# A change to a kernel

A Trainium2 kernel in raw Bass. Each change is traced through the code before it is run; then its result is given, and at the end why.

## The inputs

From the reference program:

~~~python
D_MODEL = 1024
BATCH = 1
SEQ = 512
DEPTH = 2
GRID_W = 64
CTX_LEN = 256
N_MIXERS = 2
N_FNET_LAYERS = (DEPTH + 1) // 2
N_RWKV_LAYERS = DEPTH // 2
N_VRES_LAYERS = N_RWKV_LAYERS - 1
FNET_GROUPS = 4
FNET_GROUP_DIM = D_MODEL // FNET_GROUPS
HEAD_SIZE = 64
N_HEADS = D_MODEL // HEAD_SIZE
D_DECAY_LORA = 64
D_AAA_LORA = 64
D_MV_LORA = 32
D_GATE_LORA = 128
N_DIRS = 2
N_EXPERTS = 16
D_EXPERT = 1024
CAPACITY_FACTOR = 2
NORM_EPS = 1e-6
LNX_EPS = 64e-5
CHUNK = 128
D_MIX = D_MODEL
GMLP_HEADS = 4
GMLP_HEAD_DIM = 64
GMLP_W = GMLP_HEADS * GMLP_HEAD_DIM
SSD_HEADS = 6
SSD_HEAD_DIM = 64
SSD_W = SSD_HEADS * SSD_HEAD_DIM
SSD_GROUPS = 2
SSD_STATE = 64
SSD_CONV = 4
SSD_XBC = SSD_W + 2 * SSD_GROUPS * SSD_STATE
MLA_HEADS = 6
MLA_NOPE = 64
MLA_ROPE = 32
MLA_V = 64
MLA_W = MLA_HEADS * MLA_V
MLA_Q_RANK = 384
MLA_KV_RANK = 256
ROPE_BASE = 10000.0
D_FF = 4 * D_MODEL
EPS = 1e-6
IN_WIDTHS = (2 * GMLP_W, SSD_W, SSD_XBC, SSD_HEADS, MLA_Q_RANK, MLA_KV_RANK, MLA_ROPE)
def setup_inputs(seed=0):
    out = dict(first_inputs(seed))
    for name, value in second_inputs(seed + 1).items():
        if name != "x":
            out[name + "_2"] = value
    return out
def setup_inputs(seed=0):
    import zlib
    import numpy as np
    out = dict(_drawn_inputs(seed))
    spreads = {}
    factors = {'ada_b': 3.055,
     'fnet_bo': 8.0,
     'rw_w1': 3.51,
     'rw_w2': 3.481,
     'rw_lnx_b': 8.0,
     'gmlp_v_norm_g_2': 8.0,
     'gmlp_b_s_2': 8.0,
     'ssd_conv_b_2': 2.832,
     'ssd_norm_g_2': 4.084,
     'mla_q_norm_g_2': 8.0,
     'mla_kv_norm_g_2': 8.0,
     'final_norm_g_2': 2.816}
    for name, (base, spread) in spreads.items():
        noise = np.random.default_rng([zlib.crc32(name.encode()), seed]).standard_normal(out[name].shape)
        drawn = base * np.exp(spread * noise) if base else spread * noise
        out[name] = __import__('jax').numpy.asarray(drawn.astype(out[name].dtype))
    for name, factor in factors.items():
        out[name] = (out[name] * factor).astype(out[name].dtype)
    return out
~~~

## The kernel

This version passes the check below. Parts that the changes do not touch are left out, as marked.

~~~python
import math
from contextlib import ExitStack
import numpy as np
import concourse.bass as bass
from concourse import mybir
F32 = mybir.dt.float32
F32R = mybir.dt.float32r
ALU = mybir.AluOpType
ACT = mybir.ActivationFunctionType
AX = mybir.AxisListType.X
P = 128
D = 1024
KT = D // P
TX, TC = 512, 256
TA = TX + TC
SEGS = ((0, TX), (TX, TC))
XSEG = ((0, TX),)
# ... lines 18 to 31 left out
def vec_layout():
    off, at = 0, {}
# ... lines 34 to 38 left out
        at[name] = off
# ... lines 40 to 42 left out
def weight_plan(a):
# ... lines 44 to 51 left out
    def moe(i):
# ... lines 53 to 119 left out
def build(nc, a, out, table):
    marks = {}
    ctx = ExitStack()
    with ctx:
# ... lines 124 to 143 left out
        small = sb("small", [P, 256])
        gsc = small[:, 80:144].rearrange("p (l n k c) -> p l n k c", l=2, n=2, c=2)
        SCRW = 22900
        scr, scr_r = both("scr", [P, SCRW])
# ... lines 148 to 150 left out
        def S(off, *dims, of=scr):
            n = int(np.prod(dims))
            assert off + n <= SCRW, (off, dims)
            t = of[:, off:off + n]
            if len(dims) == 2:
                return t.rearrange("p (a b) -> p a b", b=dims[1])
            if len(dims) == 3:
                return t.rearrange("p (a b c) -> p a b c", b=dims[1], c=dims[2])
            if len(dims) == 4:
                return t.rearrange("p (a b c d) -> p a b c d", b=dims[1], c=dims[2], d=dims[3])
            return t
# ... lines 162 to 186 left out
        tensor_done, vector_done, scalar_done, pool_done = (sems[e] for e in "TVAG")
# ... lines 188 to 190 left out
        def did(e, ins, name=None, by=1):
            count[e] += by
            if name is not None:
                assert name not in marks, name
                marks[name] = (e, count[e])
        def at(step):
            e, v = table.get(step, ("T", 1)) if not table else table[step]
            return sems[e], v
        def later(eng, step):
            e, v = table.get(step, ("T", 1)) if not table else table[step]
            fresh = waited.get((eng.engine, e), 0) < v
            if fresh:
                waited[eng.engine, e] = v
            return fresh
# ... lines 205 to 218 left out
        def bank(pe, key):
            while nbank[0] % 8 in pinned:
                nbank[0] += 1
            b = nbank[0] % 8
            nbank[0] += 1
            if owner[b] is not None:
                if later(pe, "free." + owner[b]):
                    pe.wait_ge(*at("free." + owner[b]))
            owner[b] = key
            marks["bank." + key] = ("bank", b)
            return ps[:, b, :]
# ... lines 230 to 240 left out
        def weight(pe, name, of=ring):
# ... lines 242 to 311 left out
        V, A_, T_, G_ = "V", "A", "T", "G"
        def col(name, i):
            return vec[:, VEC[name] + i:VEC[name] + i + 1]
        NEXT = {"moe0": "n1", "post": "m1", "moe1": "n20", "wout0": "n30", "mlp0": "n21", "wout1": "n31", "mlp1": "end"}
        EARLY = ["m0"] + list(NEXT.values()) if STOP is None else list(NEXT.values())[:-1]
        def residual_scalar(act, tag, segs, norm, tiles=range(KT)):
            w = sum(s[1] for s in segs)
            if norm in SQUARES:
                for m in tiles:
                    if later(act, f"{tag}.x{m}"):
                        act.wait_ge(*at(f"{tag}.x{m}"))
                    for n, sq in enumerate(SQUARES[norm]):
                        scale = col("final_g", m) if n else 1.0
                        did(A_, act.activation(sq[:, m, :], X[:, m, 0:w], ACT.Square, scale=scale).then_inc(scalar_done, 1))
                    marks[f"{norm}.sq{m}"] = (A_, count[A_])
                    if norm in HIGH:
                        if later(act, f"{norm}.u{m}"):
                            act.wait_ge(*at(f"{norm}.u{m}"))
                        did(A_, act.activation(HHI[:, m, :], H[:, m, 0:TX], ACT.Copy).then_inc(scalar_done, 1), f"{HIGH[norm]}hh{m}")
                        if m == 4:
                            high_weights(act, int(norm[2]), 0)
                        if m == 5:
                            high_weights(act, int(norm[2]), 1)
                return
            for m in tiles if norm in EARLY else ():
                if later(act, f"{tag}.x{m}"):
                    act.wait_ge(*at(f"{tag}.x{m}"))
                did(A_, act.activation(H[:, m, 0:w], X[:, m, 0:w], ACT.Square).then_inc(scalar_done, 1), f"{norm}.sq{m}")
# ... lines 340 to 359 left out
        def root_scalar(act, tag, segs):
            rs = small_rs
            for s0, sn in segs:
                t = tile(act, f"{tag}.ss{s0}")
                did(A_, act.activation(rs[:, s0:s0 + sn], t[:, 0:sn], ACT.Sqrt if tag in ADA_OF else ACT.Abs_reciprocal_sqrt, bias=eps[:, 0:1], scale=1.0 / D).then_inc(scalar_done, 1), f"free.{tag}.ss{s0}")
        def shift_scalar(act, tag, segs, behind=None):
# ... lines 366 to 396 left out
        def low_vector(dve, norm, m):
# ... lines 398 to 400 left out
            did(V, dve.tensor_tensor(H_r[:, m, 0:TX], H[:, m, 0:TX], HHI[:, m, :].bitcast(F32), ALU.subtract).then_inc(vector_done, 1), f"{t0}hl{m}")
# ... lines 402 to 412 left out
        def mean_vector(dve, norm, to, tmp=None):
            t = tile(dve, f"{norm}.ss0")
            if norm == "n20":
                did(V, dve.tensor_scalar(tmp, t, 1.0 / D, EPS, ALU.mult, ALU.add).then_inc(vector_done, 1), f"free.{norm}.ss0")
                t = tile(dve, f"{norm}.ss1")
                did(V, dve.tensor_scalar(to, t, 1.0 / D, None, ALU.mult).then_inc(vector_done, 1), f"free.{norm}.ss1")
                dve.wait_ge(*own(dve, V))
                did(V, dve.scalar_tensor_tensor(to, tmp, EPS, to, ALU.mult, ALU.add).then_inc(vector_done, 1))
            else:
                did(V, dve.tensor_scalar(to, t, 1.0 / D, EPS, ALU.mult, ALU.add).then_inc(vector_done, 1), f"free.{norm}.ss0")
# ... lines 423 to 475 left out
        def ada_tensor(pe, b, last=False):
# ... lines 477 to 481 left out
        def ada_copy(act, b):
# ... lines 483 to 486 left out
            did(A_, act.activation(AP_[:, b % 2, :], t[:, 0:256], ACT.Copy).then_inc(scalar_done, 1), f"adc.{b}")
        def ada_bias(act, b):
# ... lines 489 to 492 left out
            for j in range(2):
                did(A_, act.activation(ada[:, layer, m + j, :], t[:, 256 + 2 * j:258 + 2 * j], ACT.Identity,
                                       bias=col("ada_b", 48 * layer + m + j)).then_inc(scalar_done, 1))
            marks[f"adb.{b}"] = marks[f"free.ad.{b}"] = (A_, count[A_])
        def ada_scalar(act, b, last=False):
# ... lines 498 to 512 left out
        def linear_tensor(pe, tag, wname, rhs, segs, ready, mtiles=8, kt=KT, between=None, behind=None):
# ... lines 514 to 529 left out
        def residual_vector(dve, tag, segs, gate=None, norm=None, tiles=range(KT), scale=None):
            w = sum(s[1] for s in segs)
            if gate is not None:
                gate_vector(dve, *gate)
            if norm in ADA_OF and norm in SQUARES:
                gain_vector(dve, *ADA_OF[norm])
                t = tile(dve, f"rb{ADA_OF[norm][0]}")
                did(V, dve.tensor_copy(RB, t[0:NE, 0:2]).then_inc(vector_done, 1), f"free.rb{ADA_OF[norm][0]}")
            for m in tiles:
                for i, (s0, sn) in enumerate(segs):
                    t = tile(dve, f"{tag}.{m}.{s0}")
                    x = X[:, m, s0:s0 + sn]
                    if scale is not None:
                        dve.wait_ge(*own(dve, V))
                        did(V, dve.tensor_tensor(scale[1], t, scale[0], ALU.mult).then_inc(vector_done, 1), f"free.{tag}.{m}.{s0}")
                        dve.wait_ge(*own(dve, V))
                        did(V, dve.tensor_tensor(x, scale[1], x, ALU.add).then_inc(vector_done, 1))
                        continue
                    if gate is None:
                        ins = dve.tensor_tensor(x, t[:, 0:sn], x, ALU.add)
                    else:
                        ins = dve.scalar_tensor_tensor(x, t[:, 0:sn], ada[:, gate[0], 24 * gate[1] + 16 + m, i:i + 1], x, ALU.mult, ALU.add)
                    did(V, ins.then_inc(vector_done, 1), f"free.{tag}.{m}.{s0}")
                marks[f"{tag}.x{m}"] = (V, count[V])
                if norm in SQUARES:
                    scaled_vector(dve, norm, m)
                    if norm in HIGH and m == 6:
                        low_weights(dve, int(norm[2]), 0)
                    if norm in HIGH and m:
                        low_vector(dve, norm, m - 1)
                if norm in EARLY and m >= 2:
                    norm_sum(dve, norm, m - 1, w)
            if KT - 1 in tiles and norm in HIGH:
                low_vector(dve, norm, KT - 1)
            if norm in EARLY and KT - 1 in tiles:
                norm_sum(dve, norm, KT - 1, w)
# ... lines 566 to 569 left out
        def fnet_tensor(pe):
# ... lines 571 to 584 left out
            for s0, sn, tts in ((TX, TC, (4, 5)), (0, TX, (0, 1, 2, 3))):
                def table_of(n, cs):
                    return DFT_T[:, n, cs * TX:cs * TX + TX] if s0 == 0 else DFT_TC[:, n, cs * TC:cs * TC + TC]
# ... lines 588 to 592 left out
                for n, tt in enumerate(tts):
                    ins = pe.matmul(b[:, 0:sn], ZH[:, tt, :], table_of(n, 0), start=n == 0, stop=n == len(tts) - 1)
                did(T_, ins.then_inc(tensor_done, 1), f"fh.{s0}")
                for g in range(4):
                    b = bank(pe, f"f2.{g}.{s0}")
                    for cs in range(2):
                        for n, tt in enumerate(tts):
# ... lines 600 to 605 left out
            linear_tensor(pe, "fo", "fwo", lambda k, s0, sn: H[:, k, s0:s0 + sn], SEGS, lambda k: f"fy.{k}",
                          between=lambda n: ada_tensor(pe, ADA_FO[0] + n), behind=lambda k: router_part(pe, 0, k))
        def fnet_scalar(act):
            if later(act, "fz"):
                act.wait_ge(*at("fz"))
            for tt in range(6):
                for gg in range(2):
                    if gg:
                        t = tile(act, f"f1.{tt}.{gg}").rearrange("p (g c) -> p g c", c=256)
                        for lo, hi in ((0, P), (P + 1, 2 * P)):
                            did(A_, act.activation(Z[:, tt, 2:4, lo:hi], t[:, :, lo:hi], ACT.Copy).then_inc(scalar_done, 1))
                        did(A_, act.activation(ZH[:, tt, 64:P].rearrange("p (g c) -> p g c", c=32)[:, :, 0:1], t[:, :, P:P + 1],
                                               ACT.Copy).then_inc(scalar_done, 1), f"free.f1.{tt}.{gg}")
                    if (2 * tt + gg) % 3 < 2:
                        ada_scalar(act, ADA_F1[0] + (2 * tt + gg) // 3 * 2 + (2 * tt + gg) % 3)
            for s0, sn in (SEGS[1], SEGS[0]):
                y = YH[1 if s0 else 0]
                t = tile(act, f"fh.{s0}")
                did(A_, act.activation(y, t[:, 0:sn], ACT.Copy).then_inc(scalar_done, 1), f"free.fh.{s0}")
                for g in range(4):
                    if g % 2:
                        t = tile(act, f"f2.{g}.{s0}")
                        did(A_, act.activation(H[:, 2 * g + 1, s0 + 1:s0 + sn], t[:, sn - 1:0:-1], ACT.Copy).then_inc(scalar_done, 1))
                        did(A_, act.activation(H[:, 2 * g + 1, s0:s0 + 1], t[:, 0:1], ACT.Copy).then_inc(scalar_done, 1))
                        did(A_, act.activation(H[:, 2 * g, s0:s0 + sn], t[:, 0:sn], ACT.Copy).then_inc(scalar_done, 1), f"free.f2.{g}.{s0}")
                        act.wait_ge(*own(act, A_))
                        did(A_, act.activation(H[0:1, 2 * g + 1, s0:s0 + sn], y[32 * g:32 * g + 1, :], ACT.Copy).then_inc(scalar_done, 1))
# ... lines 633 to 635 left out
            for n in range(4):
                residual_scalar(act, "fo", SEGS, "m0", (2 * n, 2 * n + 1))
                ada_scalar(act, ADA_FO[0] + n)
        def fnet_vector(dve):
# ... lines 640 to 648 left out
            for s0, sn in (SEGS[1], SEGS[0]):
# ... lines 650 to 664 left out
            for k in range(KT):
                for i, (s0, sn) in enumerate(SEGS):
                    did(V, dve.tensor_scalar(X[:, k, s0:s0 + sn], X[:, k, s0:s0 + sn], fb[:, k, i:i + 1], None, ALU.add).then_inc(vector_done, 1))
            dve.wait_ge(*own(dve, V))
            residual_vector(dve, "fo", SEGS, (0, 0), "m0")
        HT = S(0, 6, D)
# ... lines 671 to 677 stand in the diff
            if j in (3, 7):
                return H_r[:, 0:4, TX:TA] if j == 3 else H_r[:, 4:8, TX:TA]
            if j in (4, 5):
                t = ring_r[:, place["yh"][0], 1024 * (j - 4):1024 * (j - 3)]
            else:
                t = S(4096 if j == 0 else 5120, D, of=scr_r)
# ... lines 684 to 686 left out
        def gated_high(act, j):
# ... lines 688 to 694 left out
            if j == 7:
                steps.append("ux1.15")
            for step in steps:
                if later(act, step):
# ... lines 699 to 704 stand in the diff
            did(V, dve.scalar_tensor_tensor(quarters(YSX_r[:, j, :]), quarters(YSX[:, j, :]), GC[:, j:j + 1], YHI(j).bitcast(F32),
                                            ALU.mult, ALU.subtract).then_inc(vector_done, 1), f"yl.{j}")
        HDC = S(18432, 256)
        HIC = S(18688, 2, P)
        GM = S(19200, 6, 256)
        GM_r = S(19200, 6, 256, of=scr_r)
        HTL = S(0, 6, D, of=scr_r)
        HTH = [[S(10240 + D * tt if tt < 4 else 16384 + D * (tt - 4), D, of=scr_r) for tt in range(6)],
               [S(14336 + D * tt, D, of=scr_r) for tt in range(4)]]
# ... lines 714 to 718 left out
        HIX = S(22208, 4, P)
        MX = S(22720, 8)
        M8 = scr[0:NE, 22728:22736]
        RANK = scr[0:NE, 19200 + TA:19200 + 2 * TA]
# ... lines 723 to 729 stand in the diff
            return H[:, :, :].rearrange("p k t -> p (k t)")[:, 3072 * q:3072 * q + 3072].rearrange(
                "p (k e c) -> p k e c", k=KT, c=96)
        def moe_segs(i):
            return SEGS if i == 0 else XSEG
        FACTOR = 1.0
        z_banks = {}
        RSC, RB = small[:, 144:150], small[0:NE, 152:154]
        LZ = scr[0:NE, 19200 + TA:19200 + 2 * TA]
        def router_begin(pe, i):
# ... lines 739 to 745 left out
            for s0, sn in moe_segs(i):
                z_banks[i, s0] = bank(pe, f"z{i}.{s0}")
                pinned.add((nbank[0] - 1) % 8)
        def router_part(pe, i, k):
# ... lines 750 to 752 left out
            for s0, sn in moe_segs(i):
# ... lines 754 to 778 left out
        def router_scalar(act, i):
# ... lines 780 to 782 left out
            root_scalar(act, f"m{i}", moe_segs(i))
# ... lines 784 to 786 left out
            did(A_, act.activation(RSC[:, 0:ntt], t[:, 0:ntt], ACT.Copy, scale=FACTOR).then_inc(scalar_done, 1), f"free.rc{i}")
            act.wait_ge(*own(act, A_))
        def router_vector(dve, i):
            for s0, sn in moe_segs(i):
                if later(dve, f"free.m{i}.ss{s0}"):
                    dve.wait_ge(*at(f"free.m{i}.ss{s0}"))
            w = sum(sg[1] for sg in moe_segs(i))
            did(V, dve.reciprocal(small_rs[:, 0:w], small_rs[:, 0:w]).then_inc(vector_done, 1), f"rs{i}")
            dve.wait_ge(*own(dve, V))
            for s0, sn in moe_segs(i):
# ... lines 797 to 800 left out
            for n, (s0, sn) in enumerate(moe_segs(i)):
                did(V, dve.tensor_scalar(LZ[:, s0:s0 + sn], LZ[:, s0:s0 + sn], RB[:, n:n + 1], None, ALU.add).then_inc(vector_done, 1), f"lz{i}" if n == len(moe_segs(i)) - 1 else None)
        def experts_tensor(pe, i, gather, spread):
            def product(nm, e, stat_x, stat_c):
                bx = bank(pe, f"{nm}x{i}.{e}")
                bc = bank(pe, f"{nm}c{i}.{e}") if i == 0 else None
                for half in range(2):
                    ks = range(4 * half, 4 * half + 4)
                    for k in ks:
# ... lines 810 to 812 left out
                        for n in range(2):
                            w = weight(pe, f"w{nm}{i}.{e}.{half}.{n}")
                            ins = pe.matmul(bx[64 * n:64 * n + 64, :], stat_x(k), w[:, k % 4, :], start=k == 0, stop=k == KT - 1)
                    for k in ks if i == 0 else ():
                        for n in range(4):
                            w = weight(pe, f"w{nm}{i}.{e}.{half}.{n // 2}")
                            o = 256 * (n % 2)
                            ins = pe.matmul(bc[32 * n:32 * n + 32, 0:256], stat_c(k), w[:, k % 4, o:o + 256],
# ... lines 821 to 862 left out
        def experts_scalar(act, i, spread):
            def turned(e):
# ... lines 865 to 868 left out
                did(A_, act.activation(HIX[:, :, :].rearrange("p f c -> p (f c)"), t, ACT.Copy).then_inc(scalar_done, 1), f"free.hx{i}.{e}")
                if i == 0:
                    t = tile(act, f"hc{i}.{e}")
                    did(A_, act.activation(HIC[:, :, :].rearrange("p f c -> p (f c)"), t[:, 0:256], ACT.Copy).then_inc(scalar_done, 1), f"free.hc{i}.{e}")
                marks[f"hi{i}.{e}"] = (A_, count[A_])
            def out(e):
                t = tile(act, f"dx{i}.{e}")
                for n in range(2):
                    o = 64 * (e % 2)
                    did(A_, act.activation(YSX[o:o + 64, e // 2, 512 * n:512 * n + 512], t[64 * n:64 * n + 64, :], ACT.Copy).then_inc(scalar_done, 1))
                marks[f"free.dx{i}.{e}"] = (A_, count[A_])
                if i == 0:
                    t = tile(act, f"dc{i}.{e}")
                    o = 32 * (e % 4)
                    for n in range(4):
                        did(A_, act.activation(YSC[o:o + 32, e // 4, 256 * n:256 * n + 256], t[32 * n:32 * n + 32, 0:256],
                                               ACT.Copy).then_inc(scalar_done, 1))
                    marks[f"free.dc{i}.{e}"] = (A_, count[A_])
            for e in range(NE):
# ... lines 888 to 898 left out
                if i == 1:
                    for j in {12: (0, 1), 13: (2, 3), 15: (4, 5)}.get(e, ()):
# ... lines 901 to 907 left out
            marks[f"ys{i}"] = (A_, count[A_])
        def experts_vector(dve, i, onehot, take, spread):
            for e in range(NE):
# ... lines 911 to 918 left out
                    if later(dve, f"free.gc{i}.{e}"):
                        dve.wait_ge(*at(f"free.gc{i}.{e}"))
                    did(V, dve.tensor_tensor(HDC, t[:, 0:256], HDC, ALU.mult).then_inc(vector_done, 1), f"free.uc{i}.{e}")
                marks[f"hd{i}.{e}"] = (V, count[V])
                if e % 4 == 0 and e < 12:
# ... lines 924 to 932 stand in the diff
                yield (j, "", j) if j < 8 else (j, "c", j - 8)
        def moe_tensor(pe, i):
            segs = moe_segs(i)
            ntt = 6 if i == 0 else 4
            for tt in range(ntt):
                if tt == 2:
                    if later(pe, f"aff{i}"):
                        pe.wait_ge(*at(f"aff{i}"))
                    for n, (s0, sn) in enumerate(segs):
# ... lines 942 to 960 left out
            def gather(q):
# ... lines 962 to 968 left out
                for k in range(KT):
                    b = bank(pe, f"xs{i}.{q}.{k}")
                    for lo, w, tts in ((0, 256, range(4)), (256, 128, (4, 5))) if i == 0 else ((0, 256, range(4)),):
                        for tt in tts:
                            o = slice(k * P, k * P + P)
# ... lines 974 to 977 left out
            def spread(part):
                if later(pe, f"sel{i}"):
                    pe.wait_ge(*at(f"sel{i}"))
                for n, pre, j in spread_items(i, part):
                    w, s0 = (TX, 0) if pre == "" else (TC, TX)
                    for nm, src, r in (("pb", POSM, 32), ("ab", AT, 0)):
                        b = bank(pe, f"{nm}{i}.{pre}{j}")
                        did(T_, pe.matmul(b[:, 0:w], sel[r:r + NE, n, :], src[:, s0:s0 + w], start=True, stop=True).then_inc(tensor_done, 1), f"{nm}{i}.{pre}{j}")
            experts_tensor(pe, i, gather, spread)
            for m in range(KT) if i == 1 else ():
                b = bank(pe, f"mo1.{m}.0")
                for j in range(8):
                    if later(pe, f"yl.{j}"):
                        pe.wait_ge(*at(f"yl.{j}"))
                    pe.matmul(b, YSX_r[:, j, m * P:m * P + P], SMX_r[:, j, :], start=j == 0, stop=False)
                    ins = pe.matmul(b, YHI(j)[:, m // 2, (m % 2) * P:(m % 2) * P + P], SMX_r[:, j, :], start=False, stop=j == 7)
                did(T_, ins.then_inc(tensor_done, 1), f"mo1.{m}.0")
# ... lines 995 to 1011 stand in the diff
                act.wait_ge(*at(f"lg{i}"))
            did(A_, act.activation(AFF[:, 0:ntt, :], AFF[:, 0:ntt, :], ACT.Exp).then_inc(scalar_done, 1), f"ex{i}")
            for tt in range(ntt):
                if tt == 2:
                    for s0, sn in moe_segs(i):
                        t = tile(act, f"at{i}.{s0}")
                        did(A_, act.activation(AT[:, s0:s0 + sn], t[0:NE, 0:sn], ACT.Copy).then_inc(scalar_done, 1), f"free.at{i}.{s0}")
# ... lines 1019 to 1021 left out
            def rounded(tt):
                did(A_, act.activation(HTH[i][tt], HT[:, tt, :], ACT.Copy).then_inc(scalar_done, 1), f"hth{i}.{tt}")
            act.wait_ge(*own(act, A_))
            if i == 0:
                for n, b in enumerate(range(*ADA_TOPK)):
# ... lines 1027 to 1032 left out
            def spread(part):
                for n, pre, j in spread_items(i, part):
                    w = TX if pre == "" else TC
                    t = tile(act, f"ab{i}.{pre}{j}")
                    if n >= 2:
                        if later(act, f"free.pb{i}.{'' if n - 2 < 8 else 'c'}{n - 2 if n - 2 < 8 else n - 10}"):
# ... lines 1039 to 1045 stand in the diff
            w = TA if i == 0 else TX
            t = tile(dve, f"rt{i}")[:, 0:ntt * NE].rearrange("p (t e) -> p t e", e=NE)
            did(V, dve.tensor_reduce(MX[:, 0:ntt], t, AX, ALU.max).then_inc(vector_done, 1))
            dve.wait_ge(*own(dve, V))
            did(V, dve.tensor_tensor(AFF[:, 0:ntt, :], t, MX[:, 0:ntt].unsqueeze(2).to_broadcast([P, ntt, NE]),
                                     ALU.subtract).then_inc(vector_done, 1), f"lg{i}")
# ... lines 1052 to 1060 left out
            for s0, sn in segs:
# ... lines 1062 to 1072 left out
            for s0, sn in segs:
# ... lines 1074 to 1082 left out
            def onehot(q):
# ... lines 1084 to 1086 left out
                for tt in range(ntt):
                    c = CAPX if tt < 4 else CAPC
                    did(V, dve.tensor_tensor(
                        GM_r[:, tt, 0:4 * c].rearrange("p (e c) -> p e c", c=c),
                        iota[:, 0:c].unsqueeze(1).to_broadcast([P, 4, c]),
                        POST[:, tt, 4 * q:4 * q + 4].unsqueeze(2).to_broadcast([P, 4, c]), ALU.is_equal).then_inc(vector_done, 1))
# ... lines 1093 to 1102 left out
                    t = tile(dve, f"xs{i}.{q}.{k}")
                    did(V, dve.tensor_scalar(xs[:, k, :, 0:64], t[:, 0:256].rearrange("p (e c) -> p e c", c=64), ada[:, i, 24 + k, 0:1], None, ALU.add).then_inc(vector_done, 1), None if i == 0 else f"free.xs{i}.{q}.{k}")
                    if i == 0:
                        did(V, dve.tensor_scalar(xs[:, k, :, 64:96], t[:, 256:384].rearrange("p (e c) -> p e c", c=32), ada[:, i, 24 + k, 1:2], None, ALU.add).then_inc(vector_done, 1), f"free.xs{i}.{q}.{k}")
            onehot(0)
# ... lines 1108 to 1127 stand in the diff
                    pool.wait_ge(*at(f"hth{i}.{tt}"))
                did(G_, pool.tensor_tensor(HTL[:, tt, :], HT[:, tt, :], HTH[i][tt].bitcast(F32), ALU.subtract).then_inc(pool_done, 1))
            marks[f"htl{i}"] = (G_, count[G_])
            if later(pool, f"xs{i}.3.{KT - 1}"):
                pool.wait_ge(*at(f"xs{i}.3.{KT - 1}"))
# ... lines 1133 to 1143 left out
        def jsegs(j):
            return XSEG if j in (0, 5) else SEGS
        def rw_tensor(pe):
            def xj(j):
                return lambda k, s0, sn: XJ[:, k, s0:s0 + sn]
            def down(tag, wn, j, last_name, of=XJ):
                w = weight(pe, wn)
                for s0, sn in jsegs(j):
                    b = bank(pe, f"{tag}.{s0}")
                    for k in range(KT):
                        if later(pe, f"xj{j}.{k}"):
                            pe.wait_ge(*at(f"xj{j}.{k}"))
                        ins = pe.matmul(b[:, 0:sn], w[:, k, :], of[:, k, s0:s0 + sn], start=k == 0, stop=k == KT - 1)
# ... lines 1157 to 1161 left out
            for d in range(2):
                for m in range(KT):
                    for s0, sn in SEGS:
# ... lines 1165 to 1174 left out
            def head_norm(m):
                if later(pe, f"ksq.{m}"):
                    pe.wait_ge(*at(f"ksq.{m}"))
                for s0, sn in SEGS:
                    b = bank(pe, f"kn.{m}.{s0}")
                    did(T_, pe.matmul(b[:, 0:sn], bones[:, :], SQ[:, s0:s0 + sn], start=True, stop=True).then_inc(tensor_done, 1), f"kn.{m}.{s0}")
            for m in range(KT):
                w = weight(pe, f"wk.{m // 2}")
                for s0, sn in SEGS:
# ... lines 1184 to 1196 left out
                for d in range(2):
                    for s0, sn in SEGS:
# ... lines 1199 to 1231 left out
        def rw_vector(dve):
            def sub(k, o0, n, i0):
                did(V, dve.tensor_tensor(XX[:, k, o0:o0 + n], H[:, k, i0:i0 + n], H[:, k, o0:o0 + n], ALU.subtract).then_inc(vector_done, 1))
            def neg(out_, in_):
                did(V, dve.tensor_scalar(out_, in_, -1.0, None, ALU.mult).then_inc(vector_done, 1))
            for k in range(KT):
# ... lines 1238 to 1241 left out
                if k < 2:
                    did(V, dve.tensor_tensor(xx[:, :, 1:64], hx[:, :, 0:63], hx[:, :, 1:64], ALU.subtract).then_inc(vector_done, 1))
                    neg(xx[:, :, 0:1], hx[:, :, 0:1])
                elif k < 4:
                    did(V, dve.tensor_tensor(xx[:, :, 0:63], hx[:, :, 1:64], hx[:, :, 0:63], ALU.subtract).then_inc(vector_done, 1))
# ... lines 1247 to 1280 left out
            for m in range(KT):
# ... lines 1282 to 1300 left out
                for d, AS in ((0, AS0), (1, AS1)):
                    did(V, dve.tensor_scalar(ST[3 + d], AS, col("ka", m), small[:, 32 + m:33 + m], ALU.mult, ALU.add).then_inc(vector_done, 1))
# ... lines 1303 to 1307 left out
                did(V, dve.scalar_tensor_tensor(ST[0], KS[m % 2], col("kk", m), RN, ALU.mult, ALU.mult).then_inc(vector_done, 1))
# ... lines 1309 to 1332 left out
        def rw_scalar(act):
# ... lines 1334 to 1343 left out
            def lora(tag, row, func, segs):
                for s0, sn in segs:
                    t = tile(act, f"{tag}.{s0}")
                    did(A_, act.activation(LH[:, row, s0:s0 + sn], t[:, 0:sn], func).then_inc(scalar_done, 1), f"free.{tag}.{s0}")
            lora("lw", 0, ACT.Tanh, SEGS)
            for d in range(2):
                for m in range(KT):
# ... lines 1351 to 1355 left out
                    for s0, sn in SEGS:
                        t = tile(act, f"zw{d}.{m}.{s0}")
                        did(A_, act.activation(ST[s][:, s0:s0 + sn], t[:, 0:sn], ACT.Sigmoid, bias=col("w0", 8 * d + m)).then_inc(scalar_done, 1), f"free.zw{d}.{m}.{s0}")
# ... lines 1359 to 1362 left out
            for m in range(KT):
# ... lines 1364 to 1366 left out
                for s0, sn in SEGS:
                    t = tile(act, f"k.{m}.{s0}")
                    did(A_, act.activation(KS[m % 2][:, s0:s0 + sn], t[:, 0:sn], ACT.Copy).then_inc(scalar_done, 1), f"free.k.{m}.{s0}")
# ... lines 1370 to 1375 left out
                did(A_, act.activation(SQ, KS[m % 2], ACT.Square, scale=col("kk", m)).then_inc(scalar_done, 1), f"ksq.{m}")
                if m:
                    store_keys(m - 1)
                for d, AS in ((0, AS0), (1, AS1)):
                    for s0, sn in SEGS:
                        t = tile(act, f"a{d}.{m}.{s0}")
                        did(A_, act.activation(AS[:, s0:s0 + sn], t[:, 0:sn], ACT.Sigmoid, bias=col("a0", 8 * d + m)).then_inc(scalar_done, 1), f"free.a{d}.{m}.{s0}")
# ... lines 1383 to 1400 left out
            for tag in ("v", "r", "g"):
# ... lines 1402 to 1405 left out
                for m in range(KT):
# ... lines 1407 to 1410 left out
                    for tt in range(3 * (m % 2), 3 * (m % 2) + 3) if tag == "v" else ():
                        t = tile(act, f"v.{m // 2}.{tt}")
                        did(A_, act.activation(ST[s][:, 256 * (tt % 3):256 * (tt % 3) + 256], t[:, 0:256], ACT.Copy).then_inc(scalar_done, 1), f"free.v.{m // 2}.{tt}")
                    if tag != "v":
                        t = tile(act, f"{tag}.{m}.0")
                        did(A_, act.activation(ST[s][:, 0:TX], t, ACT.Copy).then_inc(scalar_done, 1), f"free.{tag}.{m}.0")
# ... lines 1417 to 1460 left out
        off = 12288 + 4 * TA
# ... lines 1462 to 1474 left out
        off = 12288 + 10 * TA
        ZS = [take_scr(8, CH) for _ in range(2)]
        off = 12288 + 12 * TA
        LM = take_scr(2, LEVELS * CH)
        RST = take_scr(512)
        off = 0
# ... lines 1481 to 1487 left out
        NM = [[held(2 + 2 * d + l // 4, (l % 4) * 512, 8, CH) for l in range(LEVELS)] for d in range(2)]
# ... lines 1489 to 1517 left out
        def chunk_mask(pool, un, l):
# ... lines 1519 to 1522 left out
            if u >= 2:
                last = f"G{u - 2}.{l}.1" if l else f"xi{u - 2}.1.1"
                if later(pool, last):
                    pool.wait_ge(*at(last))
# ... lines 1527 to 1540 left out
        def chunk_evict(act, u, d, c, img, first):
            sc = SC[u // 2 % 2][d]
            for b4 in range(4):
# ... lines 1544 to 1550 left out
                did(A_, act.activation(odd(sc[rows(1 - q), 8 * g:8 * g + 8, :], 1)[:, :, 0:CH],
                                       t[rows(1 - q), :, 0:CH], ACT.Copy).then_inc(scalar_done, 1))
                did(A_, act.activation(odd(sc[rows(q), 8 * g:8 * g + 8, :], 0)[:, :, 0:CH],
                                       t[rows(q), :, 0:CH], ACT.Copy).then_inc(scalar_done, 1), f"nb{u}.{b4}")
# ... lines 1555 to 1616 left out
        def wkv_scalar(act):
            def factor(un, l):
                u, d, c, img, first = un
                for g in range(2):
                    t = tile(act, f"G{u}.{l}.{g}")
                    did(A_, act.activation(GT[d][:, 4 * g:4 * g + 4, :], pairs(t), ACT.Copy).then_inc(scalar_done, 1), f"free.G{u}.{l}.{g}")
            def solution(u, d, c, img, first):
                sv = SV[u // 2 % 2][d]
                for g in range(2):
                    t = pairs(tile(act, f"S{u}.{g}"))
                    for q in range(2):
                        did(A_, act.activation(sv[q][rows(1 - q), 4 * g:4 * g + 4, :], t[rows(1 - q)], ACT.Copy).then_inc(scalar_done, 1))
                    marks[f"free.S{u}.{g}"] = (A_, count[A_])
            steps = list(units())
            for n in range(NCH + 1):
# ... lines 1632 to 1634 left out
                for u, d, c, img, first in before:
                    for g in range(2):
                        t = tile(act, f"Q{u}.{g}")
                        did(A_, act.activation(QB[d][:, 4 * g:4 * g + 4, :], pairs(t), ACT.Copy).then_inc(scalar_done, 1), f"free.Q{u}.{g}")
# ... lines 1639 to 1646 left out
                for u, d, c, img, first in now:
                    for q in range(2):
                        t = tile(act, f"T{u}.{q}")
                        did(A_, act.activation(odd(BKT[d], q), t.rearrange("p (h c) -> p h c", c=CH), ACT.Copy).then_inc(scalar_done, 1), f"free.T{u}.{q}")
# ... lines 1651 to 1661 left out
        def wkv_vector(dve):
# ... lines 1663 to 1675 left out
            def update(un, l):
                u, d, c, img, first = un
                for g in range(2):
                    t = pairs(tile(dve, f"P{u}.{l}.{g}"))
                    x = XI[d][:, 4 * g:4 * g + 4, :]
                    x0 = NM[d][0][:, 4 * g:4 * g + 4, :] if l == 1 else x
                    did(V, dve.tensor_tensor(x, t, x0, ALU.add).then_inc(vector_done, 1), f"xi{u}.{l}.{g}")
# ... lines 1683 to 1899 left out
        def post_vector(dve):
            def bonus(m):
# ... lines 1902 to 1905 left out
                did(V, dve.scalar_tensor_tensor(POK[m][0], POK[m][1], col("rk", m), POK[m][0], ALU.mult, ALU.mult).then_inc(vector_done, 1), f"bs.{m}")
# ... lines 1907 to 1909 left out
            for m in range(KT):
# ... lines 1911 to 1921 left out
                did(V, dve.scalar_tensor_tensor(t, t, col("lnw", m), POB[m % 2], ALU.mult, ALU.add).then_inc(vector_done, 1), f"yb.{m}")
# ... lines 1923 to 1925 left out
                did(V, dve.scalar_tensor_tensor(YA[:, m, :], t, col("lnb", m), POV[m][1], ALU.add, ALU.mult).then_inc(vector_done, 1), f"yo.{m}")
            residual_vector(dve, "wo", XSEG, (1, 0), NEXT["post"])
        def post_scalar(act):
            def operands(m):
# ... lines 1930 to 1938 left out
                did(A_, act.activation(POB[m % 2], t, ACT.Copy).then_inc(scalar_done, 1), f"free.bo.{m}")
# ... lines 1940 to 2017 left out
        AST = S(21632, 4, 24)
# ... lines 2019 to 2022 left out
        def mla_pool(pool, l):
# ... lines 2024 to 2027 left out
            did("aux", pool.dma_start(small[0:6, 72:74], a["sm6"][:, 0:2]).then_inc(constants_in, 16), by=16)
# ... lines 2029 to 2127 left out
        def mla_scalar(act, l):
# ... lines 2129 to 2136 left out
            for nm, n, o in (("cq", 3, CQ), ("ckv", 2, CKV)):
                for m in range(n):
# ... lines 2139 to 2141 left out
                    did(A_, act.activation(o[:, m, :], t, ACT.Copy).then_inc(scalar_done, 1), f"{t0}c{nm}{m}")
# ... lines 2143 to 2151 left out
            for h in range(6):
                t = tile(act, f"{t0}q{h}")
                did(A_, act.activation(QT[0:64, h, :], t[0:64, :], ACT.Copy).then_inc(scalar_done, 1), f"{t0}qn{h}")
            for j in range(3):
                t = tile(act, f"{t0}k{j}")
                for q in range(2):
                    did(A_, act.activation(KTT[0:64, 2 * j + q, :], t[rows(q), :], ACT.Copy).then_inc(scalar_done, 1))
                marks[f"free.{t0}k{j}"] = marks[f"{t0}kt{2 * j}"] = marks[f"{t0}kt{2 * j + 1}"] = (A_, count[A_])
            for tt in range(4):
                t = tile(act, f"{t0}vt{tt}")
                did(A_, act.activation(VT[:, tt, :], t[:, 0:384], ACT.Copy).then_inc(scalar_done, 1), f"free.{t0}vt{tt}")
            def soft(n):
# ... lines 2164 to 2171 left out
                did(A_, act.activation(PB[:, n % 2, 0:w], t[:, 0:w], ACT.Exp, bias=AST[:, 1, n:n + 1], scale=SCALE,
                                       accum_out=AST[:, 2, n:n + 1]).then_inc(scalar_done, 1), f"free.{t0}sc{n}")
            def turned(n):
# ... lines 2175 to 2180 left out
                did(A_, act.activation(PTT[:, n % 2, 0:w], t[:, 0:w], ACT.Copy).then_inc(scalar_done, 1), f"free.{t0}pt{n}")
# ... lines 2182 to 2187 left out
        def mla_vector(dve, l):
# ... lines 2189 to 2224 left out
            for k in range(KT) if l == 0 else ():
                did(V, dve.scalar_tensor_tensor(X[:, k, 0:TX], X[:, k, 0:TX], col("final_g", k), RMS1, ALU.mult, ALU.mult).then_inc(vector_done, 1))
# ... lines 2227 to 2284 left out
        VS = S(22780, 2, 4)
# ... lines 2286 to 2292 left out
        def mix_tensor(pe, l):
# ... lines 2294 to 2317 left out
            for h in range(6):
                b = bank(pe, f"{t0}ab{h}")
                did(T_, pe.matmul(b, SELH[:, h, :], DT4, start=True, stop=True).then_inc(tensor_done, 1), f"{t0}ab{h}")
# ... lines 2321 to 2391 left out
        def wout_tensor(pe, l):
            t0 = f"i{l}."
            first, last = (5, 6, 7, 0, 1), (2, 3, 4)
# ... lines 2395 to 2425 left out
        def mix_scalar(act, l):
# ... lines 2427 to 2434 left out
            did(A_, act.activation(small[0:6, 70:71], SM6[:, 2 + l:3 + l], ACT.Exp).then_inc(scalar_done, 1), f"{t0}ln")
# ... lines 2436 to 2476 left out
        def mix_vector(dve, l):
# ... lines 2478 to 2506 left out
            for tt in range(4):
# ... lines 2508 to 2511 left out
                did(V, dve.scalar_tensor_tensor(GSQ, VG[:, tt, :], 1.0, VG[:, tt, :], ALU.mult, ALU.mult,
                                                accum_out=VS[:, 0, tt:tt + 1]).then_inc(vector_done, 1))
# ... lines 2514 to 2965 left out
    cs, sn = dft(256)
    c["dftC"] = np.concatenate([cs[:, 0:129], sn[:, 1:128]], 1)
    c["dftTc"] = np.concatenate([cs, -sn], 1)
    cs, sn = dft(TX)
# ... lines 2970 to 3060 left out
~~~

## The check

Each version is built for the chip and then run in the instruction-level simulator with its race detector on. The run must end, and the outputs must be finite and agree with the reference within bounds. A version can fail by a data race, a semaphore race, a deadlock, NaN or inf, wrong values, a read of memory that it has not written, or a refusal by the build. The simulator fills memory that was never written with NaN and refuses most reads of bytes that still belong to an earlier tile. The race detector takes semaphore waits and drains, with what follows from them, as order. Queue order serves between TensorE's matmuls and transposes, except in the row-tile case below; on another engine it does not order a compute instruction's write after an earlier compute instruction's read, whatever the distance. It also counts as data races, when nothing orders them, two engines on one PSUM bank and 32-partition quadrant, reads included; two matmuls from different row tiles of one tiling mode into one bank and quadrant; and two Pool instructions in which different Q7 cores both read or both write the same 16 partitions, the cores being counted from each operand's start partition. A wait on an engine's compute instruction covers its earlier compute instructions. Most reads of SBUF or PSUM bytes last written under another tensor's name are refused, padding included.

## Change 1, to the kernel above

~~~diff
--- before.py
+++ after.py
@@ -671,7 +671,10 @@
         YSX = S(6144, 8, D)
         YSX_r = S(6144, 8, D, of=scr_r)
         YSC = S(14336, 4, D)
-        GC = small[:, 160:168]
+        GC = small[:, 160:172]
+        YSC_r = S(14336, 4, D, of=scr_r)
+        RHX = [S(off, 8, P, of=scr_r) for off in (19200, 20224, 21696)]
+        RHC = [S(off, 4, P, of=scr_r) for off in (5120, 5632, 18432)]
         def YHI(j):
             if j in (1, 2):
                 return X_r[:, 4 * j - 4:4 * j, TX:TA]
@@ -699,6 +702,28 @@
                     act.wait_ge(*at(step))
             act.wait_ge(*own(act, A_))
             did(A_, act.activation(YHI(j), quarters(YSX[:, j, :]), ACT.Copy, scale=GC[:, j:j + 1]).then_inc(scalar_done, 1), f"yh.{j}")
+        def gated(dve, j):
+            pre, n, ys, last = ("x", j, YSX, 2 * j + 1) if j < 8 else ("c", j - 8, YSC, 4 * (j - 8) + 3)
+            if later(dve, f"free.d{pre}0.{last}"):
+                dve.wait_ge(*at(f"free.d{pre}0.{last}"))
+            did(V, dve.tensor_scalar(ys[:, n, :], ys[:, n, :], GC[:, j:j + 1], None, ALU.mult).then_inc(vector_done, 1), f"yg.{j}")
+        def parts_of(m):
+            return ((0, 7, 0, 3), (7, 8, 3, 4)) if m == 0 else ((0, 8, 0, 4),)
+        def rest_high(act, m):
+            o = slice(m * P, m * P + P)
+            for n, (x0, x1, c0, c1) in enumerate(parts_of(m)):
+                for step in [f"yg.{x1 - 1}", f"yg.{7 + c1}", "free.pb0.c3"] + ([f"mo0.{m - 3}.{TX}"] if m >= 3 else []):
+                    if later(act, step):
+                        act.wait_ge(*at(step))
+                did(A_, act.activation(RHX[m % 3][:, x0:x1, :], YSX[:, x0:x1, o], ACT.Copy).then_inc(scalar_done, 1))
+                did(A_, act.activation(RHC[m % 3][:, c0:c1, :], YSC[:, c0:c1, o], ACT.Copy).then_inc(scalar_done, 1), f"rh.{m}.{n}")
+        def rest_low(dve, m, n):
+            x0, x1, c0, c1 = parts_of(m)[n]
+            o = slice(m * P, m * P + P)
+            if later(dve, f"rh.{m}.{n}"):
+                dve.wait_ge(*at(f"rh.{m}.{n}"))
+            did(V, dve.tensor_tensor(YSX_r[:, x0:x1, o], YSX[:, x0:x1, o], RHX[m % 3][:, x0:x1, :].bitcast(F32), ALU.subtract).then_inc(vector_done, 1))
+            did(V, dve.tensor_tensor(YSC_r[:, c0:c1, o], YSC[:, c0:c1, o], RHC[m % 3][:, c0:c1, :].bitcast(F32), ALU.subtract).then_inc(vector_done, 1), f"rl.{m}.{n}")
         def gated_low(dve, j):
             if later(dve, f"yh.{j}"):
                 dve.wait_ge(*at(f"yh.{j}"))
@@ -723,7 +748,7 @@
         POSM = scr[32:32 + NE, 20736:20736 + TA]
         SMX = S(0, 8, TX)
         SMX_r = S(0, 8, TX, of=scr_r)
-        SMC = S(4096, 4, TC)
+        SMC_r = S(4096, 4, TC, of=scr_r)
         AB = S(5120, 2, 512)
         sel = S(19200, 12, P)
         def XS(q):
@@ -924,9 +949,10 @@
                     take(e // 4 + 1)
                 if e >= 12:
                     spread(e - 12)
-                if i == 1:
-                    for j in {12: (0, 1), 13: (2, 3), 15: (4, 5, 6, 7)}.get(e, ()):
-                        gated_low(dve, j)
+                for j in {12: (0, 1), 13: (2, 3), 15: (4, 5, 6, 7)}.get(e, ()) if i == 1 else ():
+                    gated_low(dve, j)
+                for j in {12: (0, 1, 2), 13: (3, 4, 5), 15: (6, 8, 9, 10)}.get(e, ()) if i == 0 else ():
+                    gated(dve, j)
         def spread_items(i, part):
             n = 2 if i == 1 else 3
             for j in range(n * part, n * part + n):
@@ -995,17 +1021,21 @@
             if i == 1:
                 marks["wf.yh"] = (T_, count[T_])
                 return
-            if later(pe, f"ys{i}"):
-                pe.wait_ge(*at(f"ys{i}"))
             for m in range(KT):
-                for s0, sn in segs:
-                    b = bank(pe, f"mo{i}.{m}.{s0}")
-                    ys, sm, nj, pre = (YSX, SMX, 8, "") if s0 == 0 else (YSC, SMC, 4, "c")
-                    for j in range(nj):
-                        if later(pe, f"free.pb{i}.{pre}{j}"):
-                            pe.wait_ge(*at(f"free.pb{i}.{pre}{j}"))
-                        ins = pe.matmul(b[:, 0:sn], ys[:, j, m * P:m * P + P], sm[:, j, :], start=j == 0, stop=j == nj - 1)
-                    did(T_, ins.then_inc(tensor_done, 1), f"mo{i}.{m}.{s0}")
+                bx, bc = bank(pe, f"mo0.{m}.0"), bank(pe, f"mo0.{m}.{TX}")
+                o = slice(m * P, m * P + P)
+                for n, (x0, x1, c0, c1) in enumerate(parts_of(m)):
+                    if later(pe, f"rl.{m}.{n}"):
+                        pe.wait_ge(*at(f"rl.{m}.{n}"))
+                    for j in range(x0, x1):
+                        pe.matmul(bx, YSX_r[:, j, o], SMX_r[:, j, :], start=j == 0, stop=False)
+                        ins = pe.matmul(bx, RHX[m % 3][:, j, :], SMX_r[:, j, :], start=False, stop=j == 7)
+                    if x1 == 8:
+                        did(T_, ins.then_inc(tensor_done, 1), f"mo0.{m}.0")
+                    for c in range(c0, c1):
+                        pe.matmul(bc[:, 0:TC], YSC_r[:, c, o], SMC_r[:, c, :], start=c == 0, stop=False)
+                        ins = pe.matmul(bc[:, 0:TC], RHC[m % 3][:, c, :], SMC_r[:, c, :], start=False, stop=c == 3)
+                did(T_, ins.then_inc(tensor_done, 1), f"mo0.{m}.{TX}")
         def moe_scalar(act, i):
             ntt = 6 if i == 0 else 4
             if later(act, f"lg{i}"):
@@ -1039,7 +1069,15 @@
                             act.wait_ge(*at(f"free.pb{i}.{'' if n - 2 < 8 else 'c'}{n - 2 if n - 2 < 8 else n - 10}"))
                     did(A_, act.activation(AB[:, n % 2, 0:w], t[:, 0:w], ACT.Copy).then_inc(scalar_done, 1), f"free.ab{i}.{pre}{j}")
             experts_scalar(act, i, spread)
-            residual_scalar(act, f"mo{i}", moe_segs(i), NEXT[f"moe{i}"])
+            if i == 1:
+                residual_scalar(act, "mo1", XSEG, NEXT["moe1"])
+                return
+            for m in range(3):
+                rest_high(act, m)
+            for m in range(KT):
+                if m + 3 < KT:
+                    rest_high(act, m + 3)
+                residual_scalar(act, "mo0", SEGS, NEXT["moe0"], (m,))
         def moe_vector(dve, i):
             segs = moe_segs(i)
             ntt = 6 if i == 0 else 4
@@ -1108,20 +1146,28 @@
             take(0)
             def spread(part):
                 for n, pre, j in spread_items(i, part):
-                    sn, sm = (TX, SMX) if pre == "" else (TC, SMC)
+                    sn, sm, row = (TX, SMX_r, 0) if pre == "" else (TC, SMC_r, 1)
                     t = tile(dve, f"pb{i}.{pre}{j}")
                     if later(dve, f"free.ab{i}.{pre}{j}"):
                         dve.wait_ge(*at(f"free.ab{i}.{pre}{j}"))
-                    if i == 1:
-                        ab = AB[:, n % 2, 0:sn]
-                        did(V, dve.scalar_tensor_tensor(ab, t[:, 0:sn], col("iop", 0), ab, ALU.is_equal, ALU.mult,
-                                                        accum_out=GC[:, j:j + 1]).then_inc(vector_done, 1))
-                        did(V, dve.tensor_scalar(SMX_r[:, j, :], t[:, 0:sn], col("iop", 0), None, ALU.is_equal).then_inc(vector_done, 1), f"free.pb{i}.{j}")
-                        continue
-                    did(V, dve.scalar_tensor_tensor(sm[:, j, :], t[:, 0:sn], col("iop", 0 if pre == "" else 1),
-                                                    AB[:, n % 2, 0:sn], ALU.is_equal, ALU.mult).then_inc(vector_done, 1), f"free.pb{i}.{pre}{j}")
+                    ab = AB[:, n % 2, 0:sn]
+                    did(V, dve.scalar_tensor_tensor(ab, t[:, 0:sn], col("iop", row), ab, ALU.is_equal, ALU.mult,
+                                                    accum_out=GC[:, n:n + 1]).then_inc(vector_done, 1))
+                    did(V, dve.tensor_scalar(sm[:, j, :], t[:, 0:sn], col("iop", row), None, ALU.is_equal).then_inc(vector_done, 1), f"free.pb{i}.{pre}{j}")
             experts_vector(dve, i, onehot, take, spread)
-            residual_vector(dve, f"mo{i}", segs, (i, 1), NEXT[f"moe{i}"])
+            if i == 1:
+                residual_vector(dve, "mo1", segs, (1, 1), NEXT["moe1"])
+                return
+            rest_low(dve, 0, 0)
+            gated(dve, 7)
+            gated(dve, 11)
+            rest_low(dve, 0, 1)
+            rest_low(dve, 1, 0)
+            rest_low(dve, 2, 0)
+            for m in range(KT):
+                residual_vector(dve, "mo0", segs, (0, 1), NEXT["moe0"], (m,))
+                if m + 3 < KT:
+                    rest_low(dve, m + 3, 0)
         def moe_pool(pool, i):
             for tt in range(6 if i == 0 else 4):
                 if later(pool, f"hth{i}.{tt}"):
~~~

### Trace

1. Hunks, in order.
- H1: `GC` grows from 8 to 12 columns (`small[:, 160:172]`). New views are `YSC_r`, `RHX` at 19200, 20224, 21696 (1024 words each) and `RHC` at 5120, 5632, 18432 (512 words each).
- H2: new helpers `gated`, `parts_of`, `rest_high`, `rest_low`, with marks `yg.*`, `rh.*`, `rl.*`.
- H3: `SMC` becomes `SMC_r`, 4096..5120.
- H4: `experts_vector` calls `gated` at e = 12, 13, 15 for i == 0.
- H5: the PE output loop for i == 0 uses low and high parts, two banks per m. The `ys0` and `free.pb0.*` waits go.
- H6 and H7: scalar and vector tails for i == 0 run per m.
- H7 also: the vector `spread` uses mask plus accumulated gate for both layers.

2. Is `GC` indexed alike by writer and reader? `spread_items(0, part)` gives n = 0,1,2; 3,4,5; 6,7,8; 9,10,11, yielding `(j, "c", j - 8)` from 8 on. The writer uses `GC[:, n:n + 1]`, n = 0..11. `gated` uses `GC[:, j:j + 1]` with j < 8 on `YSX` and j - 8 on `YSC`. They match. For i == 1, n equals j, so `gated_high` is unchanged. The printed users of `small` end at 154 before 160. Any user of 168:172 on a left-out line cannot be seen.

3. Is the arithmetic the same? The old product was ys × (onehot × gate). Now the accumulated row sum of (onehot × gate) is the slot's gate, since each slot takes one token or none; an empty slot gives 0. `gated` scales the row, and the 0/1 matrix spreads it. `iop` columns 0 and 1 follow `row`, as before. The high part is the rounded copy, the low part the difference, and both are multiplied by the same mask. The values agree.

4. Does the gate read race with its write, both being on Vector? At e = 12 the order is stt0, mask0, stt1, mask1, stt2, mask2, gated0, gated1, gated2. Scalar's AB copy for n = 2 waits `free.pb0.0`, and Vector waits `free.ab0.2`, so GC0 is ordered by semaphores. GC1 and GC2 have no such wait: `gated` waits only `free.dx0.3` and `free.dx0.5`.

5. Continuing: between stt2 and gated2 lie mask2, gated0 and gated1; for GC5 it is mask5, gated3, gated4; for GC10 mask10, stt11, mask11 and three `gated` calls. The Trainium skill's Vector page says a per-partition scalar read directly after its producer is stale, and that a semaphore or one intervening DVE op removes it. Every unordered pair here has at least three intervening ops, and these are reads after writes. The check's printed "whatever the distance" rule concerns writes after reads. The data is right, but a detector demanding a semaphore here would report it; this remains the main doubt.

6. `gated(dve, 7)` and `gated(dve, 11)` follow `rest_low(dve, 0, 0)`, which waits `rh.0.0`; Scalar issued that after `free.pb0.c3`. GC7 and GC11 are therefore ordered by semaphores.

7. Do the ys writes have order? Row j of `YSX` holds experts 2j and 2j+1, so last is 2j+1; row c of `YSC` holds 4c..4c+3, so last is 4c+3. `gated` waits the matching `free.dx0` or `free.dc0`. `rest_high` waits `yg.{x1 - 1}` and `yg.{7 + c1}`. For m = 0 part 0 these are yg.6 and yg.10; yg.10 comes last in (6, 8, 9, 10) and covers every row used. Part 1 waits yg.7 and yg.11. `rest_low` waits `rh`, so its in-place write follows Scalar's read, and its read follows the `gated` write through yg and rh.

8. Do the new buffers overlap live data? `RHX[0]` 19200..20224 and `RHX[1]` 20224..21248 overlap `sel` (19200..20736) and `POSM` (20736..21504). Their last PE reads are the pb and ab matmuls for c3. `free.pb0.c3` is the Vector op after the wait on `free.ab0.c3`, so it covers both matmuls. `RHC[0]` and `RHC[1]` lie on `AB` (5120..6144), whose last use is the stt before that mark.

9. `RHX[2]` is 21696..22720, over `HIX` (22208..22720) and stopping at `MX` (22720). `RHC[2]` is 18432..18944, over `HDC` and `HIC`. For m = 2 the waits are yg.7 and yg.11, which need `free.dx0.15` and `free.dc0.15`; those follow the last down products on PE, which read HIX and HIC. The owner of 21696..22208 is on a left-out line.

10. Reuse of the three slots: rest_high(3) writes slot 0 after `mo0.0.512`. That mark is on the last matmul of m = 0, reading `RHC[0]`; PE had also waited `rl.0.*`, so Vector's reads of slot 0 are covered. rest_high(7) writes slot 1 after `mo0.4.512`. Consistent.

11. Is there a cycle? Scalar: rh.0.0, rh.0.1, rh.1, rh.2, then rh.3, sq0, rh.4, sq1. Vector: rl.0.0, yg.7, yg.11, rl.0.1, rl.1, rl.2, x0, rl.3, x1, rl.4. rh.0.1 needs yg.7 and yg.11, issued after rl.0.0, which needs only rh.0.0. PE m = 0 needs rl.0.*, x0 needs PE m = 0, and rl.3 needs rh.3, needing mo0.0.512. norm_sum at m = 2 needs n1.sq1, needing x1. At the end, x7 needs PE m = 7, needing rl.7, issued after x4. No cycle.

12. Bank pressure: two banks per m, eight in all; m = 4 wraps to the banks of m = 0, freed by x0, which precedes rl.4. `start` falls once per bank: j == 0 for bx, c == 0 for bc. For m = 0 the bx group spans two parts with the same bank, and no second start clears it. `stop` and the increments fall on the last matmul of each.

13. Waits inside the expert loop: gated(5) at e = 13 needs `free.dx0.11`. `HIX` has one buffer, so the product of expert 11 must read before expert 12 is copied; it does not need Vector's e = 14. gated(6) at e = 15 needs dx 13 after all hd marks are issued. The PE and scalar placement is on left-out lines, but no printed dependency closes a cycle.

14. Operand legality: all matmul operands (`YSX_r`, `RHX`, `SMX_r`, `YSC_r`, `RHC`, `SMC_r`) are last written through `scr_r` views. The stt and mask ops each have one PSUM input. Both SBUF inputs of `rest_low` start at partition 0.

15. Repeated `residual_vector(..., (m,))` calls: `norm_sum` for m - 1 at m >= 2, and for 7 once, keep the same sequence. The named marks on the printed path carry m. `gate_vector` now runs eight times, and its body is left out; the printed call alone shows no fault. The `free.rb` branch needs n1 in both `ADA_OF` and `SQUARES`, which are on left-out lines.

16. Weighing: waits, buffer reuse, banks and arithmetic close. The riskiest new access is Vector's read of `GC[:, j:j + 1]` without a semaphore for j = 1, 2, 4, 5, 10; the line that separates it is the intervening `did(V, dve.tensor_scalar(sm[:, j, :], ...` with the `gated` calls before it. The forecast is a pass, a data race there being the next most likely result.

Verdict before the run: it passes the check (chance of passing: 63 in 100).

### Result

The version failed with a data race.

~~~text
RaceCondition: Single-core race (core 0)
READ(small) without proper synchronization with prior op WRITE(small) which is DVE instruction #284, but this READ is only synchronized with DVE instructions through #283.
Prior Instruction I-20846 : DVE TensorScalarPtr wait:S[scalar_done]>=342 out=[dt.float32@scr_set+5632:[[22900, 128], [1, 512]], dt.float32@small_set+161:[[256, 128], [1, 1]]] in=[dt.float32@ps_set+2560:[[4096, 128], [1, 512]], dt.float32@vec_set+392:[[396, 128], [1, 1]], dt.float32@scr_set+5632:[[22900, 128], [1, 512]]] op0=AluOpType.is_equal reverse0=False op1=AluOpType.mult reverse1=False apply_transpose=False is_tensor_scalar_addr=False is_scalar_tensor_tensor=True is_tensor_tensor_scan=False negate_second_output=False  update:S[vector_done]++1
Current Instruction I-20853 : DVE TensorScalarPtr out=[dt.float32@scr_set+7168:[[22900, 128], [1, 1024]]] in=[dt.float32@scr_set+7168:[[22900, 128], [1, 1024]], dt.float32@small_set+161:[[256, 128], [1, 1]]] op0=AluOpType.mult reverse0=False op1=AluOpType.bypass reverse1=False apply_transpose=False is_tensor_scalar_addr=False is_scalar_tensor_tensor=False is_tensor_tensor_scan=False negate_second_output=False  update:S[vector_done]++1
~~~

## Trying a fix

Steps 4 and 5 hold the fault: `small_set+161` is GC1, written by instruction #284 and read by `gated(dve, 1)`, ordered only through #283. Columns 0, 2 to 6 and 8 to 10 share that path; a wait inside `gated` covers every call.

~~~diff
--- before.py
+++ after.py
@@ -707,4 +707,5 @@
             if later(dve, f"free.d{pre}0.{last}"):
                 dve.wait_ge(*at(f"free.d{pre}0.{last}"))
+            dve.wait_ge(*own(dve, V))
             did(V, dve.tensor_scalar(ys[:, n, :], ys[:, n, :], GC[:, j:j + 1], None, ALU.mult).then_inc(vector_done, 1), f"yg.{j}")
         def parts_of(m):
~~~

The wait on Vector's own count stands right before the multiply, so every earlier write of `GC` is complete when it is read. It waits only for instructions already issued on Vector, so it closes no cycle, and it takes no space. What remains is a fault that the race hid: the repeated `gate_vector` call or the owner of 21696 to 22208, both on left-out lines. A pass is the likelier result. Chance of passing: 76 in 100.

The patched version passed the check.

The pass confirms that a wait on Vector's own count before the multiply is enough; the patched version was not run on a chip. "Columns 0, 2 to 6 and 8 to 10 share that path" is too wide: columns 0, 3, 6, 8 and 9 were already ordered through Scalar's AB copies. For those columns, and for 7 and 11, which step 6 found ordered, the added wait supplies no order that was missing.

## Why change 1 failed

The deciding rule is the check's: semaphore waits and drains make order, and the run shows that Vector queue order does not serve for this read after a write. Before the change, layer 0 kept the gate inside the spreading matrix and wrote no `GC`, so these lines had nothing to order.

On a chip, the Trainium skill's Vector page measured stale scalars only for back-to-back ops and says one intervening DVE op removes it. Four ops stand between here, so likely only the checker objects; this exact form is not run.

The trace in hindsight. Step 16 went wrong. Step 4 had found that `GC1` and `GC2` have no wait, and step 16 listed j = 1, 2, 4, 5, 10, a list that recounts correctly; the message confirms j = 1, the others were not reported on their own. Step 5 rightly said that a detector demanding a semaphore would report them and kept them as "the main doubt", but it left the doubt open with "The check's printed "whatever the distance" rule concerns writes after reads" and with the chip measurement about an intervening op.

To forecast a pass on that ground assumed that the detector grants Vector queue order to a read after a write. The check takes semaphore waits and drains as order and lets queue order serve between TensorE's matmuls and transposes, except in the row-tile case. The code pointed the same way: `residual_vector` puts `dve.wait_ge(*own(dve, V))` between its write of `scale[1]` and its read. A chip finding cannot settle the checker's verdict.

Step 16 ranked the right fault second. For this check it is false there that the waits close and that the intervening mask and `gated` calls separate the two accesses. The counts of intervening ops in step 5 are right. The patched version keeps every other line of the change.

To carry over. When a Vector op reads what an earlier Vector op wrote, as with an `accum_out` that becomes a per-partition scalar, find a semaphore wait or a drain, direct or through another engine, that covers the writer; intervening Vector ops do not count as order for this race detector, even where the chip measurement finds them enough.
